# A change to a kernel

A Trainium2 kernel in raw Bass. Each change is traced through the code before it is run; then its result is given, and at the end why.

## The inputs

From the reference program:

~~~python
D_MODEL = 1024
BATCH = 1
SEQ = 256
DEPTH = 1
CHUNK = 64
N_META = 16
Q_BLOCK = 128
ROPE_THETA = 10000.0
NORM_EPS = 1e-6
NEG_INF = -1e30
FOX_HEADS = 8
FOX_HEAD_DIM = 64
DSA_HEADS = 8
Q_RANK = 256
KV_RANK = 128
QK_NOPE_DIM = 64
QK_ROPE_DIM = 32
V_HEAD_DIM = 64
IDX_HEADS = 4
IDX_HEAD_DIM = 64
IDX_ROPE_DIM = 32
IDX_TOPK_MAX = 256
N_EXPERTS = 32
TOP_K = 4
D_EXPERT = D_MODEL
SWIGLU_ALPHA = 1.702
SWIGLU_LIMIT = 7.0
EXPERT_BLOCK = 128
FOX_WIDTH = FOX_HEADS * FOX_HEAD_DIM
DSA_WIDTH = DSA_HEADS * V_HEAD_DIM
IN_SPLITS = (FOX_WIDTH, FOX_WIDTH, FOX_WIDTH, FOX_HEADS, Q_RANK, KV_RANK, QK_ROPE_DIM, IDX_HEAD_DIM, IDX_HEADS, D_MODEL, D_MODEL)
D_IN = sum(IN_SPLITS)
kernel_name = 'hybrid_fox_dsa_moe_meta_layer'
_drawn_inputs = setup_inputs
def setup_inputs(seed: int = 0) -> dict:
    key = jax.random.key(seed)
    ks = jax.random.split(key, 24)
    f32 = jnp.float32
    L = DEPTH
    def nrm(k, shape, scale):
        return jax.random.normal(k, shape, f32) * scale
    def gain(k, shape):
        return 1.0 + 0.02 * jax.random.normal(k, shape, f32)
    return {
        'x': nrm(ks[0], (BATCH, SEQ, D_MODEL), 1.0),
        'meta_tokens': nrm(ks[1], (N_META, D_MODEL), 1.0),
        'norm_mix_g': gain(ks[2], (L, D_MODEL)),
        'w_in': nrm(ks[3], (L, D_MODEL, D_IN), D_MODEL ** -0.5),
        'b_forget': nrm(ks[4], (L, FOX_HEADS), 0.1),
        'q_norm_g': gain(ks[5], (L, Q_RANK)),
        'w_uq': nrm(ks[6], (L, Q_RANK, DSA_HEADS * (QK_NOPE_DIM + QK_ROPE_DIM)), Q_RANK ** -0.5),
        'kv_norm_g': gain(ks[7], (L, KV_RANK)),
        'w_uk': nrm(ks[8], (L, DSA_HEADS, QK_NOPE_DIM, KV_RANK), KV_RANK ** -0.5),
        'w_uv': nrm(ks[9], (L, DSA_HEADS, KV_RANK, V_HEAD_DIM), KV_RANK ** -0.5),
        'w_qidx': nrm(ks[10], (L, Q_RANK, IDX_HEADS * IDX_HEAD_DIM), Q_RANK ** -0.5),
        'kidx_ln_g': gain(ks[11], (L, IDX_HEAD_DIM)),
        'kidx_ln_b': nrm(ks[12], (L, IDX_HEAD_DIM), 0.02),
        'w_branch_a': nrm(ks[13], (L, FOX_WIDTH, D_MODEL), FOX_WIDTH ** -0.5),
        'w_branch_b': nrm(ks[14], (L, DSA_WIDTH, D_MODEL), DSA_WIDTH ** -0.5),
        'w_out': nrm(ks[15], (L, D_MODEL, D_MODEL), D_MODEL ** -0.5),
        'norm_ffn_g': gain(ks[16], (L, D_MODEL)),
        'w_router': nrm(ks[17], (L, D_MODEL, N_EXPERTS), D_MODEL ** -0.5),
        'b_router': nrm(ks[18], (L, N_EXPERTS), 0.01),
        'w_gate_up': nrm(ks[19], (L, N_EXPERTS, D_MODEL, 2 * D_EXPERT), D_MODEL ** -0.5),
        'b_gate_up': nrm(ks[20], (L, N_EXPERTS, 2 * D_EXPERT), 0.01),
        'w_down': nrm(ks[21], (L, N_EXPERTS, D_EXPERT, D_MODEL), D_EXPERT ** -0.5),
        'b_down': nrm(ks[22], (L, N_EXPERTS, D_MODEL), 0.01),
        'norm_final_g': gain(ks[23], (D_MODEL,)),
    }
def setup_inputs(seed=0):
    import zlib
    import numpy as np
    out = dict(_drawn_inputs(seed))
    spreads = {}
    factors = {'kv_norm_g': 3.241, 'b_gate_up': 8.0, 'b_down': 8.0, 'norm_final_g': 2.904}
    for name, (base, spread) in spreads.items():
        noise = np.random.default_rng([zlib.crc32(name.encode()), seed]).standard_normal(out[name].shape)
        drawn = base * np.exp(spread * noise) if base else spread * noise
        out[name] = jnp.asarray(drawn.astype(out[name].dtype))
    for name, factor in factors.items():
        out[name] = (out[name] * factor).astype(out[name].dtype)
    return out
~~~

## The kernel

This version passes the check below. Parts that the changes do not touch are left out, as marked.

~~~python
import concourse.bass as bass
from concourse import mybir
from contextlib import ExitStack
P = 128
D = 1024
SEQ = 256
META = 16
KEYS = META + SEQ
CH = D // P
HEADS = 8
HD = 64
NOPE, ROPE = 64, 32
QK = NOPE + ROPE
QRANK, KVRANK = 256, 128
IH, ID = 4, 64
TOPK_SEL = 64
EXPERTS, TOPK = 32, 4
ARENA = 31800
CAP = 64
PAIRS = EXPERTS // 2
RCOLS = EXPERTS + 2
EPS = 1e-6
NEG = -1e30
RANK0 = 1000.0
TAKEN = -3e38
C_QA, C_KA, C_VA, C_MID = 0, 512, 1024, 1536
MID = 8 + QRANK + KVRANK + ROPE + ID + IH
C_GA = C_MID + MID
C_GB = C_GA + D
D_IN = C_GB + D
M_F, M_CQ, M_CKV, M_KR, M_KI, M_IW = 0, 8, 264, 392, 424, 488
TILES = [(P, META), (P, META + P), (META, 0)]
WIDTH = [META + P, META + 2 * P]
K_ID, K_LT, K_ONE, K_FM, K_CM, K_IOTA, K_COS, K_SIN = 0, 128, 256, 384, 656, 928, 992, 1040
K_THR = 1088
KCOLS = 1092
SLOT = 2048
NSLOT = 8
ESLOT = 16
MIX_LOADS = 24
PAIR_LOADS = 24
UNROLL = 2
TURNS = PAIRS // UNROLL
USES = UNROLL * PAIR_LOADS // ESLOT
LAST_READ = [("mid", 2)] * 2 + [("ka", 1), ("ka", 3), ("qa", 1), ("qa", 3)] + [("va", 2)] * 2 \
    + [("gate", 2 * m + 1) for m in range(8)] + [("ba", 3)] * 2 + [("bb", 3)] * 2 \
    + [None] * 2 + [("out", 1, 1)] * 2
V_MIX, V_FFN, V_Q, V_KV, V_ROWS = 0, 8, 16, 18, 19
def mixer_jobs():
    jobs = ["vec"]
    jobs += [("xT", 0, 0), ("xT", 0, 1), ("mid", 0), ("xT", 1, 0), ("xT", 1, 1), ("mid", 1)]
    jobs += [("xT", 2, 0), ("mid", 2)]
    jobs += [("ka", k) for k in range(4)]
    jobs += [("cqT", 0), ("ckvT", 0)]
    jobs += [("qa", k) for k in range(4)]
    jobs += ["ukT", ("kkT", 0), "FT"]
    jobs += [("q", t, n) for t in range(2) for n in range(2)]
    jobs += [("kc", k) for k in range(4)]
    jobs += [("va", 0)]
    jobs += [("qiT", t) for t in range(2)]
    jobs += [("dots", t, h) for t in range(2) for h in range(IH)]
    jobs += [("va", 1), ("va", 2)]
    jobs += [("qT", t, n) for t in range(2) for n in range(2)]
    jobs += [("vb", t) for t in range(3)]
    items = attention_items()
    for i in range(len(items) + 2):
        if i < len(items):
            jobs.append(("S", i))
        if i >= 2:
            jobs.append(("PT", i - 2))
        if i % 2 == 1 and i < len(items):
            jobs.append(("gate", i // 2))
    jobs += [("ba", m) for m in range(4)]
    jobs += [("bb", m) for m in range(4)]
    jobs += [("out", 0, 0), ("out", 0, 1), ("out", 1, 0), ("out", 1, 1)]
    jobs += [("hT", 0, 0), ("hT", 0, 1), ("hT", 1, 0), ("hT", 1, 1)]
    return jobs
def attention_items():
    return [(b, t, h) for b in range(2) for t in range(2) for h in range(HEADS)]
WARM_UP = 3
ROT = 6
def build(nc, x, meta, w_in, b_forget, w_uq, w_uk, w_uv, w_qidx, kln_g, kln_b, w_a, w_b, w_out,
          norm_mix_g, norm_ffn_g, q_norm_g, kv_norm_g, w_router, b_router, w_gu, b_gu, w_dn, b_dn,
          norm_final_g, consts, out):
    f32, i32 = mybir.dt.float32, mybir.dt.int32
    ALU, ACT, AX = mybir.AluOpType, mybir.ActivationFunctionType, mybir.AxisListType
    JOBS = mixer_jobs()
    JOB = {name: n for n, name in enumerate(JOBS)}
    ITEMS = attention_items()
    ctx = ExitStack()
    with ctx:
        def sb(name, cols, dt=f32):
            return ctx.enter_context(nc.sbuf_tensor(name, [P, cols], dt))
        def sem(name):
            return ctx.enter_context(nc.semaphore(name))
        ring = sb("ring", NSLOT * SLOT)
        kst = sb("kst", KCOLS)
        h1 = sb("h1", 2 * D)
        vraw = sb("vraw", P)
        vT = sb("vT", V_ROWS)
        biasT = sb("biasT", 16 * EXPERTS)
        wr = sb("wr", CH * EXPERTS)
        bfor = sb("bfor", HEADS)
        klng = sb("klng", ID)
        klnb = sb("klnb", ID)
        brt = sb("brt", EXPERTS)
        st = sb("st", 64)
        rk = sb("rk", 8 * EXPERTS)
        gates = sb("gates", 2 * RCOLS)
        rank = sb("rank", 2 * RCOLS)
# ... lines 111 to 115 left out
        def take(n):
            at[0] += n
            assert at[0] <= ARENA, at[0]
            return arena[:, at[0] - n:at[0]]
# ... lines 120 to 124 left out
        mid = take(3 * MID).rearrange("p (t n) -> p t n", t=3)
# ... lines 126 to 172 left out
        braw = arena[0:EXPERTS, at[0]:at[0] + 2 * D]
# ... lines 174 to 187 left out
        ident = kst[:, K_ID:K_ID + P]
# ... lines 189 to 196 left out
        psum = ctx.enter_context(nc.psum_tensor("psum", [P, 8 * 512], f32))
        bank = [psum[:, n * 512:(n + 1) * 512] for n in range(8)]
        def banks(a, b):
            return psum[:, a * 512:b * 512]
        s_x = [sem(f"x_tile{t}_loaded") for t in range(3)]
        s_vec = sem("feature_vectors_loaded")
        s_vec2 = sem("latent_vectors_loaded")
# ... lines 204 to 208 left out
        s_bT = sem("biases_in_sbuf")
# ... lines 210 to 280 left out
        def job_bank(name):
            return bank[JOB[name] % ROT]
        def fill_begin(pe, name):
            n = JOB[name]
            if n >= ROT:
                pe.wait_ge(emptied[n % ROT], n // ROT)
        def fill_end(last, name):
            last.then_inc(filled[JOB[name] % ROT], 1)
        def wait_filled(eng, name):
            eng.wait_ge(filled[JOB[name] % ROT], JOB[name] // ROT + 1)
        def empty_end(last, name):
            last.then_inc(emptied[JOB[name] % ROT], 1)
        def wait_emptied(eng, name):
            eng.wait_ge(emptied[JOB[name] % ROT], JOB[name] // ROT + 1)
        def gate_up_done(eng, turn, u, e):
            k = PAIR_LOADS * u + 8 * e + 7
            eng.wait_ge(slot_used[place(k)], turn * USES + (k // ESLOT + 1))
        def down_done(eng, turn, u):
            k = PAIR_LOADS * u + PAIR_LOADS - 1
            eng.wait_ge(slot_used[place(k)], turn * USES + (k // ESLOT + 1))
        def slot(n):
            return ring[:, (n % NSLOT) * SLOT:(n % NSLOT + 1) * SLOT]
        def place(k):
            return (k + NSLOT) % ESLOT
        def eslot(k):
            n = place(k)
            return ring[:, n * SLOT:(n + 1) * SLOT] if n < NSLOT else more[:, (n - NSLOT) * SLOT:(n - NSLOT + 1) * SLOT]
        w_in_v = w_in[0].rearrange("(c p) n -> p c n", p=P)
        def load(sp, n, dst, src):
            if n >= NSLOT:
                wait_filled(sp, LAST_READ[n - NSLOT])
            sp.dma_start(dst, src).then_inc(slot_loaded[n % NSLOT], 16)
        def in_cols(sp, n, col, width):
            load(sp, n, slot(n)[:, 0:CH * width].rearrange("p (c n) -> p c n", c=CH),
                 w_in_v[:, :, col:col + width])
        def in_rows(sp, n, w, row):
            load(sp, n, slot(n).rearrange("p (k n) -> p k n", k=2),
                 w[0, row:row + 2 * P, :].rearrange("(k p) n -> p k n", p=P))
        def vector_rows(eng, dram, row, rows, loaded):
            eng.dma_start(vraw[row:row + rows, :], dram.rearrange("a (c p) -> (a c) p", p=P)).then_inc(loaded, 16)
        @block.sync
        def _(sp):
# ... lines 323 to 362 left out
            def rest_of_turn(turn, j):
                for kk in range(ESLOT, UNROLL * PAIR_LOADS):
                    sp.wait_ge(slot_used[place(kk)], turn * USES + kk // ESLOT)
                    if kk % PAIR_LOADS == PAIR_LOADS - 2:
                        continue
                    if kk % PAIR_LOADS == PAIR_LOADS - 1:
                        kk -= 1
                    expert_load(j, kk)
            def whole_pass(turn0):
                with sp.Fori(0, TURNS - 1) as j:
                    rest_of_turn(turn0 + j, j)
                    for kk in range(ESLOT):
                        sp.wait_ge(slot_used[place(kk)], (turn0 + j) * USES + USES)
                        expert_load(j + 1, kk)
                rest_of_turn(turn0 + (TURNS - 1), TURNS - 1)
# ... lines 378 to 384 left out
                        wait_filled(sp, job)
                expert_load(0, kk)
            whole_pass(0)
            sp.wait_ge(s_np, 1)
            n_pass = sp.value_load(npi[0:1, 0:1], min_val=1, max_val=SEQ // CAP)
            with sp.If(n_pass > 1):
                with sp.Fori(1, n_pass) as b:
                    for kk in range(ESLOT):
                        sp.wait_ge(slot_used[place(kk)], b * (TURNS * USES))
                        expert_load(0, kk)
                    whole_pass(b * TURNS)
            for t in range(2):
                for n in range(2):
                    sp.wait_ge(s_fin, 2 * t + n + 1)
                    col = slice(n * 512, (n + 1) * 512)
                    sp.dma_start(out[0, t * P:(t + 1) * P, col], fin[:, t, col]).then_inc(s_out, 16)
            sp.wait_ge(s_out, 64)
        @block.gpsimd
        def _(pool):
            nc.gpsimd.memset(st[:], 1.0).then_inc(s_clear, 1)
            nc.gpsimd.memset(mid[:, 2, :], 0.0).then_inc(s_clear, 1)
            vector_rows(pool, q_norm_g, V_Q, 2, s_vec2)
            vector_rows(pool, kv_norm_g, V_KV, 1, s_vec2)
            for dst, src in ((bfor, b_forget), (klng, kln_g), (klnb, kln_b), (brt, b_router)):
                pool.dma_start(dst[:], src.broadcast_to([P, dst.shape[1]])).then_inc(s_late, 16)
            pool.dma_start(kst[:, P:KCOLS], consts[:, P:KCOLS]).then_inc(s_kst, 16)
            pool.dma_start(wuk.rearrange("p (k r) -> p k r", k=4),
                           w_uk[0].rearrange("(k a) n r -> (a n) k r", a=2)).then_inc(s_mixw, 16)
            pool.dma_start(wuv.rearrange("p (h v) -> p h v", h=HEADS),
                           w_uv[0].rearrange("h r v -> r h v")).then_inc(s_mixw, 16)
            pool.dma_start(wq[:, :, 0:768], w_uq[0].rearrange("(c p) n -> p c n", p=P)).then_inc(s_mixw, 16)
            pool.dma_start(wq[:, :, 768:1024], w_qidx[0].rearrange("(c p) n -> p c n", p=P)).then_inc(s_mixw, 16)
            pool.dma_start(wr[:].rearrange("p (c e) -> p c e", c=CH),
                           w_router[0].rearrange("(c p) e -> p c e", p=P)).then_inc(s_wr, 16)
            for t in range(2):
                for n in range(2):
                    wait_filled(pool, ("xT", t, n))
            nc.gpsimd.memset(qaT[HD:HD + 1, :, :], 1.0).then_inc(s_clear, 1)
            wait_emptied(pool, "FT")
            for h in range(HEADS):
                pool.dma_start(kaT[HD:HD + 1, h, :], nF[h:h + 1, :]).then_inc(s_nf, 16)
        @block.scalar
        def _(sc):
            vector_rows(sc, norm_mix_g, V_MIX, CH, s_vec)
            vector_rows(sc, norm_ffn_g, V_FFN, CH, s_vec)
            sc.wait_ge(s_clear, 1)
            sc.activation(st[:, 60:61], st[:, 61:62], ACT.Sqrt)
# ... lines 432 to 437 left out
            def copy_out(name, dst, src):
                wait_filled(sc, name)
                empty_end(sc.activation(dst, src, ACT.Copy), name)
            def strips_out(name, dst, width):
                wait_filled(sc, name)
                for j in range(4):
                    ins = sc.activation(dst[0:META, 2, j * width:(j + 1) * width],
                                        job_bank(name)[32 * j:32 * j + META, 0:width], ACT.Copy)
                empty_end(ins, name)
            for t in range(2):
                copy_out(("mid", t), mid[:, t, :], job_bank(("mid", t))[:, 0:MID])
            sc.wait_ge(s_clear, 2)
            strips_out(("mid", 2), mid, MID // 4)
            sc.wait_ge(s_fz, 1)
            z, e = logf[:, 0, :], logf[:, 1, :]
# ... lines 453 to 457 left out
            for t in range(3):
                wait_emptied(sc, ("mid", t))
            for t in range(2):
                sc.activation(rel[:, 0, 0:QRANK], mid[:, t, M_CQ:M_CQ + QRANK], ACT.Square,
                              accum_out=st[:, 8 + t:9 + t]).then_inc(s_mss, 1)
                sc.wait_ge(s_mss, t + 1)
            for t in range(3):
                sc.activation(rel[:, 0, 0:KVRANK], mid[:, t, M_CKV:M_CKV + KVRANK], ACT.Square,
                              accum_out=st[:, 10 + t:11 + t]).then_inc(s_mss, 1)
                sc.wait_ge(s_mss, t + 3)
            sc.wait_ge(s_mms, 1)
            sc.activation(st[:, 8:16], st[:, 8:16], ACT.Sqrt).then_inc(s_msd, 1)
            def two_heads_out(name, dst, k, width):
                wait_filled(sc, name)
                sc.activation(dst[0:64, 2 * k, :], job_bank(name)[0:64, 0:width], ACT.Copy)
                empty_end(sc.activation(dst[0:64, 2 * k + 1, :], job_bank(name)[64:128, 0:width], ACT.Copy), name)
            for k in range(4):
                two_heads_out(("ka", k), kaT, k, KEYS)
# ... lines 476 to 487 left out
            for n in range(2 * IH):
# ... lines 489 to 493 left out
                ins = sc.activation(rel[:, n % 3, 0:WIDTH[t]], job_bank(name)[:, 0:WIDTH[t]], ACT.Relu,
                                    scale=IH ** -0.5 * ID ** -0.5)
                empty_end(ins, name)
            copy_out(("va", 1), va[:, 1, :], job_bank(("va", 1)))
            strips_out(("va", 2), va, P)
# ... lines 499 to 505 left out
            def output_tile(n):
                sc.wait_ge(s_pv, 4 * n + 4)
                dst = (oaT if n < 2 else obT)[:, :, (n % 2) * P:(n % 2 + 1) * P]
                sc.activation(dst, bank[6 + n % 2].rearrange("p (c k) -> p c k", c=4), ACT.Copy).then_inc(s_on, 1)
            for i, (b, t, h) in enumerate(ITEMS):
                w = WIDTH[t]
# ... lines 512 to 517 left out
                if i % 2 == 1:
                    name = ("gate", i // 2)
                    dst = (gaS if i < 16 else gbS)[:, i // 2 % CH, :]
                    wait_filled(sc, name)
                    empty_end(sc.activation(dst, job_bank(name)[:, 0:SEQ], ACT.Sigmoid), name)
                if i % 8 == 3 and i > 8:
                    output_tile(i // 8 - 1)
            output_tile(3)
            sc.dma_start(braw, b_gu[0]).then_inc(s_bias, 16)
            sc.activation(st[:, 60:61], st[:, 61:62], ACT.Sqrt)
            for t in range(2):
                for n in range(2):
                    wait_emptied(sc, ("out", t, n))
                sc.activation(sg.rearrange("p e n -> p (e n)"), h1[:, t * D:(t + 1) * D], ACT.Square,
                              accum_out=st[:, 20 + t:21 + t]).then_inc(s_hss, 1)
                sc.wait_ge(s_hms, t + 1)
                sc.activation(st[:, 22 + t:23 + t], st[:, 22 + t:23 + t], ACT.Sqrt).then_inc(s_hsd, 1)
                sc.wait_ge(s_hri, t + 1)
                sc.activation(hs[:, t, :], h1[:, t * D:(t + 1) * D], ACT.Copy,
                              scale=st[:, 22 + t:23 + t]).then_inc(s_hs, 1)
            sc.dma_start(bdn, b_dn[0]).then_inc(s_bdn, 16)
            sc.dma_start(gfin, norm_final_g.rearrange("(a n) -> a n", a=1).broadcast_to([P, D])).then_inc(s_gfin, 16)
            for t in range(2):
                sc.wait_ge(s_rmx, t + 1)
                sc.activation(rk[:, 64 + 32 * t:96 + 32 * t], rk[:, 32 * t:32 * t + 32], ACT.Exp,
                              bias=st[:, 24 + t:25 + t]).then_inc(s_rex, 1)
            sc.wait_ge(s_btf, 1)
            sc.activation(biasT[:], bank[2], ACT.Copy).then_inc(s_bT, 1)
            sc.wait_ge(s_np, 1)
            n_pass = sc.value_load(npi[0:1, 0:1], min_val=1, max_val=SEQ // CAP)
            with sc.Fori(0, n_pass) as b:
                with sc.Fori(0, TURNS) as j:
                    turn = sc.snap(b * TURNS + j)
                    for u in range(UNROLL):
                        g = turn * UNROLL + u
                        sc.wait_ge(s_pgf, g + 1)
                        sc.activation(pickgT, bank[0][:, 0:2 * P], ACT.Copy).then_inc(s_pgt, 1)
                        for e in range(2):
                            gate_up_done(sc, turn, u, e)
                            sc.activation(gl[:, e, :], banks(2 + 2 * e, 4 + 2 * e), ACT.Copy).then_inc(s_gl, 1)
                            sc.wait_ge(s_glu, g * 2 + (e + 1))
                            sc.activation(sg[:, e, :], glu[:, e, :], ACT.Sigmoid, scale=1.702).then_inc(s_sig, 1)
                        sc.wait_ge(s_dn0, g + 1)
                        sc.activation(yr[:, 0:512], bank[2], ACT.Copy).then_inc(s_y, 1)
                        down_done(sc, turn, u)
                        sc.activation(yr[:, 512:D], bank[3], ACT.Copy).then_inc(s_y, 1)
            sc.activation(st[:, 60:61], st[:, 61:62], ACT.Sqrt)
            for t in range(2):
                sc.wait_ge(s_acc[t], n_pass * PAIRS)
# ... lines 567 to 571 left out
        def _(dve):
            v = nc.vector
            chain = [0]
            def link(ins):
                chain[0] += 1
                ins.then_inc(s_dch, 1)
                dve.wait_ge(s_dch, chain[0])
            def scaled(dst, src, vec, cols):
                return v.tensor_tensor(dst, src, vec.unsqueeze(2).broadcast_to([P] + cols), ALU.mult)
            def rope4(dst1, dst2, x1, x2, c, s, tmp):
                a, b_, c_, d_ = tmp
                v.tensor_tensor(a, x1, c, ALU.mult)
                v.tensor_tensor(b_, x2, s, ALU.mult)
                v.tensor_tensor(c_, x1, s, ALU.mult)
                link(v.tensor_tensor(d_, x2, c, ALU.mult))
                v.tensor_tensor(dst1, a, b_, ALU.subtract)
                return v.tensor_tensor(dst2, c_, d_, ALU.add)
            def input_scale(t):
                rows = TILES[t][0]
                dve.wait_ge(s_ss, t + 1)
                v.tensor_scalar(st[:, 3 + t:4 + t], st[:, t:t + 1], 1.0 / D, EPS, ALU.mult, ALU.add).then_inc(s_ms, 1)
                dve.wait_ge(s_sd, t + 1)
                link(v.reciprocal(st[:, 3 + t:4 + t], st[:, 3 + t:4 + t]))
                src = h1[:, t * D:(t + 1) * D] if t < 2 else xs[0:META, 2 * D:3 * D]
                v.tensor_scalar(xs[0:rows, t * D:(t + 1) * D], src, st[0:rows, 3 + t:4 + t], None,
                                ALU.mult).then_inc(s_xs, 1)
            def input_features(t):
                rows, col = TILES[t]
                for n in range(2 if t < 2 else 1):
                    name = ("xT", t, n)
                    wait_filled(dve, name)
                    cs = 4 if t < 2 else CH
                    src = job_bank(name)[:, 0:cs * rows].rearrange("p (c k) -> p c k", c=cs)
                    empty_end(scaled(xnT[:, 4 * n:4 * n + cs, col:col + rows], src,
                                     vT[:, V_MIX + 4 * n:V_MIX + 4 * n + cs], [cs, rows]), name)
            dve.wait_ge(s_clear, 1)
            input_scale(0)
            wait_filled(dve, "vec")
            empty_end(v.tensor_copy(vT[:], job_bank("vec")[:, 0:V_ROWS]), "vec")
            wait_emptied(dve, "vec")
            input_features(0)
            for t in (1, 2):
                input_scale(t)
                input_features(t)
            dve.wait_ge(s_late, 64)
            for t in range(3):
                wait_emptied(dve, ("mid", t))
            z = logf[:, 0, :].rearrange("p (t h) -> p t h", t=3)
            v.tensor_tensor(z, mid[:, :, M_F:M_F + HEADS], bfor[:].unsqueeze(1).broadcast_to([P, 3, HEADS]),
                            ALU.add).then_inc(s_fz, 1)
            ki = mid[:, :, M_KI:M_KI + ID]
            kc = kk[:, :, 0:ID]
            link(v.tensor_reduce(st[:, 32:35], ki, AX.X, ALU.add))
            link(v.tensor_scalar(st[:, 32:35], st[:, 32:35], 1.0 / ID, None, ALU.mult))
            link(v.tensor_tensor(kc, ki, st[:, 32:35].unsqueeze(2).broadcast_to([P, 3, ID]), ALU.subtract))
            sqv = sq[:, 0:3 * ID].rearrange("p (t n) -> p t n", t=3)
            link(v.tensor_tensor(sqv, kc, kc, ALU.mult))
            link(v.tensor_reduce(st[:, 13:16], sqv, AX.X, ALU.add))
            dve.wait_ge(s_mss, 5)
            v.tensor_scalar(st[:, 8:10], st[:, 8:10], 1.0 / QRANK, EPS, ALU.mult, ALU.add)
            v.tensor_scalar(st[:, 10:13], st[:, 10:13], 1.0 / KVRANK, EPS, ALU.mult, ALU.add)
            v.tensor_scalar(st[:, 13:16], st[:, 13:16], 1.0 / ID, EPS, ALU.mult, ALU.add).then_inc(s_mms, 1)
            dve.wait_ge(s_fl, 1)
            v.scalar_tensor_tensor(logf[:, 2, :], logf[:, 0, :], 0.0, logf[:, 1, :], ALU.min,
                                   ALU.subtract).then_inc(s_logf, 1)
            dve.wait_ge(s_msd, 1)
            link(v.reciprocal(st[:, 8:16], st[:, 8:16]))
            for t in range(2):
                ins = v.tensor_scalar(mid[:, t, M_CQ:M_CQ + QRANK], mid[:, t, M_CQ:M_CQ + QRANK],
                                      st[:, 8 + t:9 + t], None, ALU.mult)
            ins.then_inc(s_cqn, 1)
            for t in range(3):
                ins = v.tensor_scalar(mid[:, t, M_CKV:M_CKV + KVRANK], mid[:, t, M_CKV:M_CKV + KVRANK],
                                      st[:, 10 + t:11 + t], None, ALU.mult)
            ins.then_inc(s_ckn, 1)
            link(v.tensor_tensor(kc, kc, st[:, 13:16].unsqueeze(2).broadcast_to([P, 3, ID]), ALU.mult))
            link(v.tensor_tensor(kc, kc, klng[:].unsqueeze(1).broadcast_to([P, 3, ID]), ALU.mult))
            link(v.tensor_tensor(kc, kc, klnb[:].unsqueeze(1).broadcast_to([P, 3, ID]), ALU.add))
            link(v.tensor_copy(kk[:, :, ID:ID + ROPE], mid[:, :, M_KR:M_KR + ROPE]))
            dve.wait_ge(s_kst, 16)
            tmp3 = [rt[:, 48 * n:48 * n + 48].rearrange("p (t n) -> p t n", t=3) for n in range(8)]
# ... lines 653 to 656 left out
            wait_filled(dve, ("cqT", 0))
            empty_end(scaled(cqT, job_bank(("cqT", 0))[:].rearrange("p (c k) -> p c k", c=2),
                             vT[:, V_Q:V_Q + 2], [2, SEQ]), ("cqT", 0))
            wait_filled(dve, ("ckvT", 0))
            empty_end(v.tensor_scalar(ckvT, job_bank(("ckvT", 0))[:, 0:KEYS], vT[:, V_KV:V_KV + 1], None,
                                      ALU.mult), ("ckvT", 0))
            wait_filled(dve, ("kkT", 0))
            v.tensor_copy(kiT[0:ID, :], job_bank(("kkT", 0))[0:ID, 0:KEYS])
            empty_end(v.tensor_copy(kcat[NOPE:QK, :, :],
                                    job_bank(("kkT", 0))[ID:ID + ROPE, 0:KEYS].unsqueeze(1)
                                    .broadcast_to([ROPE, HEADS, KEYS])), ("kkT", 0))
            wait_filled(dve, "FT")
            empty_end(v.tensor_scalar(nF[0:HEADS, :], job_bank("FT")[0:HEADS, 0:KEYS], -(HD ** 0.5), None,
                                      ALU.mult), "FT")
            for t in range(2):
# ... lines 672 to 683 left out
            for n in range(2 * IH):
# ... lines 685 to 688 left out
                ins = v.scalar_tensor_tensor(isc[:, t, 0:w], rel[:, n % 3, 0:w],
                                             mid[:, t, M_IW + h:M_IW + h + 1], base, ALU.mult, ALU.add)
                ins.then_inc(s_relu, 1)
                dve.wait_ge(s_relu, n + 1)
# ... lines 693 to 752 left out
            def pick_tile(t, col):
                return v.tensor_tensor(pick[:, t, :].rearrange("p (e j) -> p e j", e=2),
                                       iota.unsqueeze(1).broadcast_to([P, 2, CAP]),
                                       rk3[:, t, col].unsqueeze(2).broadcast_to([P, 2, CAP]), ALU.is_equal)
            def pick_pair(col):
                pick_tile(0, col)
                return pick_tile(1, col)
            def gate_pair(col):
                for t in range(2):
                    ins = v.tensor_tensor(pickg[:, t, :].rearrange("p (e j) -> p e j", e=2),
                                          pick[:, t, :].rearrange("p (e j) -> p e j", e=2),
                                          gt3[:, t, col].unsqueeze(2).broadcast_to([P, 2, CAP]), ALU.mult)
                return ins
            def gathered(n):
                for k in range(2):
                    dve.wait_ge(s_gath, n * 2 + (k + 1))
                    scaled(xg[:, 4 * k:4 * k + 4, :], bank[k].rearrange("p (c j) -> p c j", c=4),
                           vT[:, V_FFN + 4 * k:V_FFN + 4 * k + 4], [4, P]).then_inc(s_xg, 1)
            def add_rows(n):
                for t in range(2):
                    dve.wait_ge(s_sc, n * 2 + (t + 1))
                    half = h1[:, t * D:(t + 1) * D]
                    v.tensor_tensor(half, half, banks(4 + 2 * t, 6 + 2 * t), ALU.add).then_inc(s_acc[t], 1)
# ... lines 776 to 779 left out
            def add_projected(t, n):
                name = ("out", t, n)
                wait_filled(dve, name)
                dst = h1[:, t * D + 512 * n:t * D + 512 * (n + 1)]
                empty_end(v.tensor_tensor(dst, dst, job_bank(name), ALU.add), name)
            def features_out(t, n):
                name = ("hT", t, n)
                wait_filled(dve, name)
                src = job_bank(name).rearrange("p (c k) -> p c k", c=4)
                empty_end(scaled(hT[:, 4 * n:4 * n + 4, t * P:(t + 1) * P], src,
                                 vT[:, V_FFN + 4 * n:V_FFN + 4 * n + 4], [4, P]), name)
            def row_scale(t):
                dve.wait_ge(s_hss, t + 1)
                v.tensor_scalar(st[:, 22 + t:23 + t], st[:, 20 + t:21 + t], 1.0 / D, EPS, ALU.mult,
                                ALU.add).then_inc(s_hms, 1)
                dve.wait_ge(s_hsd, t + 1)
                v.reciprocal(st[:, 22 + t:23 + t], st[:, 22 + t:23 + t]).then_inc(s_hri, 1)
                dve.wait_ge(s_hri, t + 1)
            def choose(t):
                dve.wait_ge(s_rt, t + 1)
                link(v.scalar_tensor_tensor(lg[:, t, :], bank[7 - t][:, 0:EXPERTS], st[:, 22 + t:23 + t],
                                            brt[:], ALU.mult, ALU.add))
                m8 = top8[:, 8 * t:8 * t + 8]
                link(v.max(m8, lg[:, t, :]))
                v.tensor_scalar(st[:, 24 + t:25 + t], m8[:, 0:1], -1.0, None, ALU.mult).then_inc(s_rmx, 1)
                link(v.memset(m8[:, 4:8], 3e38))
                link(v.match_replace(wk[:, 32 * t:32 * t + 32], m8, lg[:, t, :], TAKEN))
                v.tensor_scalar(msk[:, 32 * t:32 * t + 32], wk[:, 32 * t:32 * t + 32], TAKEN / 2, None,
                                ALU.is_lt).then_inc(s_mask, 1)
                dve.wait_ge(s_mask, t + 1)
            def rank_tile(t):
                dve.wait_ge(s_rank, t + 1)
                v.scalar_tensor_tensor(rk3[:, t, 0:EXPERTS], bank[7][:, 64 + 32 * t:96 + 32 * t], RANK0,
                                       msk[:, 32 * t:32 * t + 32], ALU.add, ALU.mult).then_inc(s_rkt, 1)
                dve.wait_ge(s_rkt, t + 1)
                pick_tile(t, slice(0, 2)).then_inc(s_pick0, 1)
# ... lines 816 to 845 left out
            n_pass = dve.value_load(npi[0:1, 0:1], min_val=1, max_val=SEQ // CAP)
            dve.wait_ge(s_bT, 1)
            bias = biasT[:].rearrange("p (m e) -> p m e", e=EXPERTS)
            STEPS = 9
            with dve.Fori(0, n_pass) as b:
                with dve.Fori(0, TURNS) as j:
# ... lines 852 to 854 left out
                    def mlink(ins):
                        step[0] += 1
                        ins.then_inc(s_moe, 1)
                        dve.wait_ge(s_moe, first + step[0])
                    for u in range(UNROLL):
# ... lines 860 to 862 left out
                        v.tensor_copy(which.rearrange("p (e j) -> p e j", e=2),
                                      ident[0:EXPERTS, bass.ds(pair, 2)].unsqueeze(2)
                                      .broadcast_to([EXPERTS, 2, CAP]))
                        mlink(pick_pair(bass.ds(pair + 2, 2)))
                        gate_pair(bass.ds(pair + 2, 2)).then_inc(s_pick, 1)
                        for e in range(2):
                            rows = banks(6, 8).rearrange("p (m j) -> p m j", m=8)
                            def with_bias(dst, src, m):
                                return v.tensor_tensor(
                                    dst.rearrange("p (m j) -> p m j", m=8), src,
                                    bias[:, m:m + 8, bass.ds(pair + e, 1)].broadcast_to([P, 8, CAP]), ALU.add)
# ... lines 874 to 894 left out
            for t in range(2):
                for n in range(2):
                    col = slice(n * 512, (n + 1) * 512)
                    v.scalar_tensor_tensor(fin[:, t, col], h1[:, t * D + n * 512:t * D + (n + 1) * 512],
                                           st[:, 30 + t:31 + t], gfin[:, col], ALU.mult,
                                           ALU.mult).then_inc(s_fin, 1)
        @block.tensor
        def _(pe):
            mm = nc.tensor.matmul
            tr = nc.tensor.transpose
            def loaded(n):
                pe.wait_ge(slot_loaded[n % NSLOT], 16 * (n // NSLOT + 1))
            def used(last, n):
                last.then_inc(slot_used[place(n)], 1)
            def win(n, width=256):
                return slot(n)[:, 0:CH * width].rearrange("p (c n) -> p c n", c=CH)
            pe.wait_ge(s_clear, 2)
            for _ in range(WARM_UP):
                mm(bank[7][:, 0:MID], mid[:, 2, 0:P], mid[:, 2, :], start=True, stop=True)
            pe.wait_ge(s_idn, 16)
            pe.wait_ge(s_vec, 32)
            pe.wait_ge(s_vec2, 32)
            fill_end(tr(job_bank("vec")[:, 0:V_ROWS], vraw[0:V_ROWS, :], ident[0:V_ROWS, 0:V_ROWS]), "vec")
            def input_rows(t):
                rows = TILES[t][0]
                pe.wait_ge(s_xs, t + 1)
                for n in range(2 if t < 2 else 1):
                    name = ("xT", t, n)
                    fill_begin(pe, name)
                    for c in range(4 if t < 2 else CH):
                        ins = tr(job_bank(name)[:, c * rows:(c + 1) * rows],
                                 xs[0:rows, t * D + (4 * n + c) * P:t * D + (4 * n + c + 1) * P],
                                 ident[0:rows, 0:rows])
                    fill_end(ins, name)
            half = MID // 2
            def mid_block(t, s):
                rows, col = TILES[t]
                name = ("mid", t)
                if s == 0:
                    for n in range(2):
                        wait_emptied(pe, ("xT", t, n))
                    fill_begin(pe, name)
                loaded(s)
                for c in range(CH):
                    ins = mm(job_bank(name)[:, s * half:(s + 1) * half], xnT[:, c, col:col + rows],
                             win(s, half)[:, c, :], start=c == 0, stop=c == CH - 1)
                if s == 1:
                    fill_end(ins, name)
            input_rows(0)
            mid_block(0, 0)
            input_rows(1)
            mid_block(0, 1)
            mid_block(1, 0)
            input_rows(2)
            mid_block(1, 1)
            def meta_strips(name, width, weight):
                fill_begin(pe, name)
                chunks = CH if weight(0, 1) is not None else 1
                for c in range(chunks):
                    for j in range(4):
                        lhs = xnT[:, c, 0:META] if chunks > 1 else ckvT[:, 0:META]
                        ins = mm(job_bank(name)[32 * j:32 * j + META, 0:width], lhs, weight(j, c),
                                 start=c == 0, stop=c == chunks - 1)
                fill_end(ins, name)
            q = MID // 4
            wait_emptied(pe, ("xT", 2, 0))
            meta_strips(("mid", 2), q, lambda j, c: win(j // 2, half)[:, c, (j % 2) * q:(j % 2 + 1) * q])
            def feature_major(name, s, k, cols, width):
                fill_begin(pe, name)
                loaded(s)
                for c in range(CH):
                    ins = mm(job_bank(name)[:, 0:width], win(s)[:, c, k * P:(k + 1) * P],
                             xnT[:, c, cols:cols + width], start=c == 0, stop=c == CH - 1)
                fill_end(ins, name)
            for k in range(4):
                feature_major(("ka", k), 2 + k // 2, k % 2, 0, KEYS)
            name = ("cqT", 0)
            fill_begin(pe, name)
            pe.wait_ge(s_cqn, 1)
            for c in range(2):
                for t in range(2):
                    ins = tr(job_bank(name)[:, c * SEQ + t * P:c * SEQ + (t + 1) * P],
                             mid[:, t, M_CQ + c * P:M_CQ + (c + 1) * P], ident)
            fill_end(ins, name)
            name = ("ckvT", 0)
            fill_begin(pe, name)
            pe.wait_ge(s_ckn, 1)
            for t, (rows, col) in enumerate(TILES):
                ins = tr(job_bank(name)[:, col:col + rows], mid[0:rows, t, M_CKV:M_CKV + KVRANK],
                         ident[0:rows, 0:rows])
            fill_end(ins, name)
            for k in range(4):
                feature_major(("qa", k), 4 + k // 2, k % 2, META, SEQ)
            pe.wait_ge(s_kst, 16)
            pe.wait_ge(s_mixw, 64)
            fill_begin(pe, "ukT")
            for k in range(4):
                ins = tr(job_bank("ukT")[:, k * P:(k + 1) * P], wuk[:, k * P:(k + 1) * P], ident)
            fill_end(ins, "ukT")
            name = ("kkT", 0)
            fill_begin(pe, name)
            pe.wait_ge(s_kk, 1)
            for t, (rows, col) in enumerate(TILES):
                ins = tr(job_bank(name)[0:QK, col:col + rows], kk[0:rows, t, :], ident[0:rows, 0:rows])
            fill_end(ins, name)
            fill_begin(pe, "FT")
            pe.wait_ge(s_logf, 1)
            lf = logf[:, 2, :].rearrange("p (t h) -> p t h", t=3)
            FT = job_bank("FT")
            for t, (rows, col) in ((2, TILES[2]), (0, TILES[0]), (1, TILES[1])):
                terms = [(lf[0:rows, t, :], ltri[0:rows, 0:rows]), (lf[0:rows, t, :], ident[0:rows, 0:rows])]
                if t < 2:
                    terms.append((lf[0:META, 2, :], ones[0:META, 0:rows]))
                if t == 1:
                    terms.append((lf[:, 0, :], ones[:, 0:rows]))
                for n, (a, b_) in enumerate(terms):
                    ins = mm(FT[0:HEADS, col:col + rows], a, b_, start=n == 0, stop=n == len(terms) - 1)
            fill_end(ins, "FT")
            wait_emptied(pe, ("cqT", 0))
            for t in range(2):
                for n in range(2):
                    name = ("q", t, n)
                    fill_begin(pe, name)
                    for c in range(2):
                        ins = mm(job_bank(name)[:], cqT[:, c, t * P:(t + 1) * P],
                                 wq[:, c, n * 512:(n + 1) * 512], start=c == 0, stop=c == 1)
                    fill_end(ins, name)
            wait_emptied(pe, ("ckvT", 0))
            wait_emptied(pe, "ukT")
            for k in range(4):
                name = ("kc", k)
                fill_begin(pe, name)
                fill_end(mm(job_bank(name)[:, 0:KEYS], ukT[:, k * P:(k + 1) * P], ckvT, start=True,
                            stop=True), name)
            def fox_values(t):
                name = ("va", t)
                rows, col = TILES[t]
                fill_begin(pe, name)
                for s in range(2):
                    loaded(6 + s)
                    for c in range(CH):
                        ins = mm(job_bank(name)[:, s * 256:(s + 1) * 256], xnT[:, c, col:col + rows],
                                 win(6 + s)[:, c, :], start=c == 0, stop=c == CH - 1)
                fill_end(ins, name)
# ... lines 1039 to 1091 left out
            def transposed(i):
                b, t, h = ITEMS[i]
                name = ("PT", i)
                fill_begin(pe, name)
                pe.wait_ge(s_pn, i + 1)
                for k in range(t + 1):
                    tr(job_bank(name)[:, k * P:(k + 1) * P], pr[:, i % 3, META + k * P:META + (k + 1) * P],
                       ident)
                fill_end(tr(job_bank(name)[0:META, 256:384], pr[:, i % 3, 0:META], ident), name)
# ... lines 1101 to 1132 left out
            for i in range(len(ITEMS) + 3):
# ... lines 1134 to 1141 left out
                if i % 2 == 1 and i < len(ITEMS):
# ... lines 1143 to 1146 left out
                    for c in range(CH):
                        ins = mm(job_bank(name)[:, 0:SEQ], win(8 + m // 2)[:, c, (m % 2) * P:(m % 2 + 1) * P],
                                 xnT[:, c, META:KEYS], start=c == 0, stop=c == CH - 1)
                    fill_end(ins, name)
            for m in range(1, 4):
                branch_block("ba", m)
            for m in range(4):
                branch_block("bb", m)
            def project(t, n, c0, c1):
                name = ("out", t, n)
                if c0 == 0:
                    fill_begin(pe, name)
                for c in range(c0, c1):
                    if t == 0 and n == 0 and c % 2 == 0:
                        pe.wait_ge(s_mg, c // 2 + 1)
                        loaded(20 + c // 2)
                    w = slot(20 + c // 2).rearrange("p (k n) -> p k n", k=2)[:, c % 2, :]
                    ins = mm(job_bank(name), gaS[:, c, t * P:(t + 1) * P], w[:, n * 512:(n + 1) * 512],
                             start=c == 0, stop=c == CH - 1)
                if c1 == CH:
                    fill_end(ins, name)
                return ins
            def residual_features(t, n):
                name = ("hT", t, n)
                fill_begin(pe, name)
                wait_emptied(pe, ("out", t, n))
                for c in range(4):
                    ins = tr(job_bank(name)[:, c * P:(c + 1) * P],
                             h1[:, t * D + (4 * n + c) * P:t * D + (4 * n + c + 1) * P], ident)
                fill_end(ins, name)
            def route(t, n):
                wait_emptied(pe, ("hT", t, n))
                wrv = wr[:].rearrange("p (c e) -> p c e", c=CH)
                for c in range(4 * n, 4 * n + 4):
                    ins = mm(bank[7 - t][:, 0:EXPERTS], hT[:, c, t * P:(t + 1) * P], wrv[:, c, :],
                             start=c == 0, stop=c == CH - 1)
                if n == 1:
                    ins.then_inc(s_rt, 1)
            def gather(k):
                for c in range(4):
                    for t in range(2):
                        ins = mm(bank[k][:, c * P:(c + 1) * P], hs[:, t, (4 * k + c) * P:(4 * k + c + 1) * P],
                                 pick[:, t, :], start=t == 0, stop=t == 1)
                ins.then_inc(s_gath, 1)
            def gather_first(t, k):
                for c in range(4):
                    ins = mm(bank[k][:, c * P:(c + 1) * P], hs[:, t, (4 * k + c) * P:(4 * k + c + 1) * P],
                             pick[:, t, :], start=t == 0 and c == 0, stop=t == 1 and c == 3)
                if t == 1:
                    ins.then_inc(s_gath, 1)
            for t in range(2):
                for n in range(2):
                    ins = project(t, n, 0, 4)
            ins.then_inc(s_half, 1)
            project(0, 0, 4, 8)
            project(0, 1, 4, 6)
            residual_features(0, 0)
            project(0, 1, 6, 8)
            project(1, 0, 4, 6)
            residual_features(0, 1)
            project(1, 0, 6, 8)
            project(1, 1, 4, 6)
            pe.wait_ge(s_wr, 16)
            route(0, 0)
            route(0, 1)
            residual_features(1, 0)
            project(1, 1, 6, 8)
            def bias_features(m0):
                for m in range(m0, m0 + 8):
                    ins = tr(bank[2][:, m * EXPERTS:(m + 1) * EXPERTS], braw[:, m * P:(m + 1) * P],
                             ident[0:EXPERTS, 0:EXPERTS])
                return ins
            last_jobs = {JOB[name] % ROT: name for name in JOBS[-ROT:]}
            pe.wait_ge(s_bias, 16)
            wait_emptied(pe, last_jobs[2])
            bias_features(0)
            pe.wait_ge(s_mask, 1)
            mk = [rk[:, 192 + 32 * t:224 + 32 * t] for t in range(2)]
            rb = bank[7]
            mm(rb[:, 64:96], ltri, mk[0], start=True, stop=True)
            mm(rb[:, 96:160], ones, mk[0].unsqueeze(1).broadcast_to([P, 2, EXPERTS]), start=True,
               stop=False).then_inc(s_rank, 1)
            route(1, 0)
            residual_features(1, 1)
            pe.wait_ge(s_pick0, 1)
            pe.wait_ge(s_hs, 1)
            wait_emptied(pe, last_jobs[0])
            gather_first(0, 0)
            wait_emptied(pe, last_jobs[1])
            route(1, 1)
            gather_first(0, 1)
            pe.wait_ge(s_mask, 2)
            mm(rb[:, 96:128], ltri, mk[1], start=False, stop=False)
            mm(rb[:, 128:160], ones, mk[1], start=False, stop=True).then_inc(s_rank, 1)
            bias_features(8).then_inc(s_btf, 1)
            pe.wait_ge(s_pick0, 2)
# ... lines 1243 to 1247 left out
            for n in range(2, ROT):
                wait_emptied(pe, last_jobs[n])
            def expert_pair(turn, u):
                g = turn * UNROLL + u
                base = PAIR_LOADS * u
                def arrived(k):
                    n = place(base + k)
                    before = MIX_LOADS // NSLOT if n < NSLOT else 0
                    pe.wait_ge(slot_loaded[n], turn * (16 * USES) + 16 * (before + (base + k) // ESLOT + 1))
                def features(e):
                    pe.wait_ge(s_gl, g * 2 + (e + 1))
                    for m in range(CH):
                        ins = tr(bank[6 + m // 4][:, (m % 4) * P:(m % 4 + 1) * P],
                                 gl[:, e, m * P:(m + 1) * P], ident)
                    ins.then_inc(s_tf, 1)
                for e in range(2):
                    for c in range(CH):
                        if e == 0 and c % 4 == 0:
                            pe.wait_ge(s_xg, g * 2 + (c // 4 + 1))
                        if e == 0 and c == 2:
                            pe.wait_ge(s_pick, g + 1)
                            for t in range(2):
                                ins = tr(bank[0][:, t * P:(t + 1) * P], pickg[:, t, :], ident)
                            ins.then_inc(s_pgf, 1)
                        if e == 1 and c == 0:
# ... lines 1273 to 1275 left out
                        for n in range(2):
                            for h in range(2):
                                ins = mm(bank[2 + 2 * e + n][h * CAP:(h + 1) * CAP, :],
                                         xg[:, c, e * CAP:(e + 1) * CAP],
                                         eslot(base + k)[:, h * D + n * 512:h * D + (n + 1) * 512],
# ... lines 1281 to 1284 left out
                        if e == 1 and c == 2:
                            for n in range(2):
                                for h in range(2):
                                    mm(bank[2 + n][h * CAP:(h + 1) * CAP, :],
                                       which[:, h * CAP:(h + 1) * CAP],
                                       bdn[:, n * 512:(n + 1) * 512], start=True, stop=False)
# ... lines 1291 to 1310 left out
                for t in range(2):
# ... lines 1312 to 1315 left out
                    ins.then_inc(s_sc, 1)
            pe.wait_ge(s_bT, 1)
            pe.wait_ge(s_bdn, 16)
            with pe.Fori(0, n_pass) as b:
# ... lines 1320 to 1323 left out
_INS = ['x', 'meta_tokens', 'w_in', 'b_forget', 'w_uq', 'w_uk', 'w_uv', 'w_qidx', 'kidx_ln_g', 'kidx_ln_b',
# ... lines 1325 to 1343 left out
def kernel(**inputs):
# ... lines 1345 to 1350 left out
    for name in _INS:
        a = _np.ascontiguousarray(inputs[name])
        arrays[f"in_{name}"] = a
        aps[name] = nc.dram_tensor(f"in_{name}", a.shape, _mybir.dt.from_np(a.dtype), kind="ExternalInput").ap()
    consts = _constants(_np)
    arrays["consts"] = consts
    aps["consts"] = nc.dram_tensor("consts", consts.shape, _mybir.dt.float32, kind="ExternalInput").ap()
    out = nc.dram_tensor("out", (1, SEQ, D), _mybir.dt.float32, kind="ExternalOutput").ap()
# ... lines 1359 to 1366 left out
~~~

## The check

Each version is built for the chip and then run in the instruction-level simulator with its race detector on. The run must end, and the outputs must be finite and agree with the reference within bounds. A version can fail by a data race, a semaphore race, a deadlock, NaN or inf, wrong values, a read of memory that it has not written, or a refusal by the build. The simulator fills memory that was never written with NaN and refuses most reads of bytes that still belong to an earlier tile. The race detector takes semaphore waits and drains, with what follows from them, as order. Queue order serves between TensorE's matmuls and transposes, except in the row-tile case below; on another engine it does not order a compute instruction's write after an earlier compute instruction's read, whatever the distance. It also counts as data races, when nothing orders them, two engines on one PSUM bank and 32-partition quadrant, reads included; two matmuls from different row tiles of one tiling mode into one bank and quadrant; and two Pool instructions in which different Q7 cores both read or both write the same 16 partitions, the cores being counted from each operand's start partition. A wait on an engine's compute instruction covers its earlier compute instructions. Most reads of SBUF or PSUM bytes last written under another tensor's name are refused, padding included.

## Change 1, to the kernel above

~~~diff
--- before.py
+++ after.py
@@ -46,10 +46,11 @@
     + [("gate", 2 * m + 1) for m in range(8)] + [("ba", 3)] * 2 + [("bb", 3)] * 2 \
     + [None] * 2 + [("out", 1, 1)] * 2
 V_MIX, V_FFN, V_Q, V_KV, V_ROWS = 0, 8, 16, 18, 19
+LATENT = 32
 def mixer_jobs():
     jobs = ["vec"]
     jobs += [("xT", 0, 0), ("xT", 0, 1), ("mid", 0), ("xT", 1, 0), ("xT", 1, 1), ("mid", 1)]
-    jobs += [("xT", 2, 0), ("mid", 2)]
+    jobs += [("xT", 2, 0), ("mid", 2), "vec2"]
     jobs += [("ka", k) for k in range(4)]
     jobs += [("cqT", 0), ("ckvT", 0)]
     jobs += [("qa", k) for k in range(4)]
@@ -403,8 +404,8 @@
         def _(pool):
             nc.gpsimd.memset(st[:], 1.0).then_inc(s_clear, 1)
             nc.gpsimd.memset(mid[:, 2, :], 0.0).then_inc(s_clear, 1)
-            vector_rows(pool, q_norm_g, V_Q, 2, s_vec2)
-            vector_rows(pool, kv_norm_g, V_KV, 1, s_vec2)
+            vector_rows(pool, q_norm_g, LATENT, 2, s_vec2)
+            vector_rows(pool, kv_norm_g, LATENT + V_KV - V_Q, 1, s_vec2)
             for dst, src in ((bfor, b_forget), (klng, kln_g), (klnb, kln_b), (brt, b_router)):
                 pool.dma_start(dst[:], src.broadcast_to([P, dst.shape[1]])).then_inc(s_late, 16)
             pool.dma_start(kst[:, P:KCOLS], consts[:, P:KCOLS]).then_inc(s_kst, 16)
@@ -607,7 +608,7 @@
             dve.wait_ge(s_clear, 1)
             input_scale(0)
             wait_filled(dve, "vec")
-            empty_end(v.tensor_copy(vT[:], job_bank("vec")[:, 0:V_ROWS]), "vec")
+            empty_end(v.tensor_copy(vT[:, 0:V_Q], job_bank("vec")[:, 0:V_Q]), "vec")
             wait_emptied(dve, "vec")
             input_features(0)
             for t in (1, 2):
@@ -619,6 +620,9 @@
             z = logf[:, 0, :].rearrange("p (t h) -> p t h", t=3)
             v.tensor_tensor(z, mid[:, :, M_F:M_F + HEADS], bfor[:].unsqueeze(1).broadcast_to([P, 3, HEADS]),
                             ALU.add).then_inc(s_fz, 1)
+            wait_filled(dve, "vec2")
+            empty_end(v.tensor_copy(vT[:, V_Q:V_ROWS], job_bank("vec2")[:, 0:V_ROWS - V_Q]), "vec2")
+            wait_emptied(dve, "vec2")
             ki = mid[:, :, M_KI:M_KI + ID]
             kc = kk[:, :, 0:ID]
             link(v.tensor_reduce(st[:, 32:35], ki, AX.X, ALU.add))
@@ -913,8 +917,7 @@
                 mm(bank[7][:, 0:MID], mid[:, 2, 0:P], mid[:, 2, :], start=True, stop=True)
             pe.wait_ge(s_idn, 16)
             pe.wait_ge(s_vec, 32)
-            pe.wait_ge(s_vec2, 32)
-            fill_end(tr(job_bank("vec")[:, 0:V_ROWS], vraw[0:V_ROWS, :], ident[0:V_ROWS, 0:V_ROWS]), "vec")
+            fill_end(tr(job_bank("vec")[:, 0:V_Q], vraw[0:V_Q, :], ident[0:V_Q, 0:V_Q]), "vec")
             def input_rows(t):
                 rows = TILES[t][0]
                 pe.wait_ge(s_xs, t + 1)
@@ -959,6 +962,11 @@
             q = MID // 4
             wait_emptied(pe, ("xT", 2, 0))
             meta_strips(("mid", 2), q, lambda j, c: win(j // 2, half)[:, c, (j % 2) * q:(j % 2 + 1) * q])
+            n = V_ROWS - V_Q
+            pe.wait_ge(s_vec2, 32)
+            fill_begin(pe, "vec2")
+            fill_end(tr(job_bank("vec2")[:, 0:n], vraw[LATENT:LATENT + n, :],
+                        ident[LATENT:LATENT + n, LATENT:LATENT + n]), "vec2")
             def feature_major(name, s, k, cols, width):
                 fill_begin(pe, name)
                 loaded(s)
~~~

### Trace

1. The hunks, in order.
 - `LATENT = 32`: a new constant, used as a partition of `vraw` and of `ident`.
 - `mixer_jobs`: "vec2" is inserted after ("mid", 2). Every later job number, and so its bank `JOB % ROT` and its count `JOB // ROT`, moves by one.
 - Pool: the q_norm rows go to vraw[32:34] and the kv_norm row to vraw[32+18-16] = vraw[34:35], both on `s_vec2`.
 - DVE "vec": the copy shrinks to vT[:, 0:16].
 - DVE after `z`: waits for "vec2", copies 3 columns to vT[:, 16:19], empties, waits.
 - PE "vec": the transpose shrinks to 16 rows and the `s_vec2` wait goes.
 - PE after the meta strips: waits `s_vec2` >= 32, then transposes vraw[32:35] with ident[32:35, 32:35] into the "vec2" bank.

2. Are the bytes of the two transposes written first? "vec" reads vraw[0:16]: rows 0..7 and 8..15 come from the two Activation-queue DMAs on `s_vec`, and `pe.wait_ge(s_vec, 32)` remains. "vec2" reads rows 32, 33 and 34: two DMAs of 16 each, and `pe.wait_ge(s_vec2, 32)` needs both in full. The Trainium skill's DMA page says that only the full increment means all data landed; 32 is the full sum of the only two DMAs on this semaphore. Closed.

3. Are the operands legal? Input [3, 128] and identity [3, 3] both start at partition 32, a row-tile boundary, and the output is [128, 3] from partition 0. The diagonal block of the identity at 32:35 is itself an identity. It lies in kst columns 0:128; `pe.wait_ge(s_idn, 16)` stands earlier on PE, while the Pool load writes columns 128 and up. Closed.

4. Can the row tile at 32 collide with another row tile in its bank? Job numbers: vec 0, xT00 1, xT01 2, mid0 3, xT10 4, xT11 5, mid1 6, xT20 7, mid2 8, vec2 9. Bank 9 % 6 = 3. Its earlier user is mid0, and `fill_begin` waits emptied[3] >= 1, which ACT's copy of mid0 gives. The next user is job 15: ka 10-13, cqT 14, ckvT 15; it waits emptied[3] >= 2, which is DVE's copy of "vec2". All are ordered by semaphores, against PE and between DVE and ACT alike.

5. Is vT[:, 16:19] read before DVE writes it? Its readers are the cqT and ckvT `scaled`/`tensor_scalar` lines, later on DVE. `wait_emptied(dve, "vec2")` waits for the copy's own completion. vT[:, 0:16] feeds V_MIX and V_FFN, covered by `wait_emptied(dve, "vec")`. Closed.

6. Can the new DVE wait block the early part? PE reaches "vec2" after the mid2 strips, needing xT20 emptied and `s_vec2`. DVE reaches its wait after `input_features(2)`, `s_late` and the mid empties, none of which needs "vec2". Emptying mid2 needs ACT's strips, which need `s_clear` 2 and filled mid2. No cycle there.

7. The shift of all later jobs: most uses go through `job_bank`, `fill_begin` and `wait_filled`, which follow the number. Where is a bank a literal? The tail uses bank[2] for `bias_features`, bank[0] and bank[1] for `gather_first`, and guards them with `last_jobs = {JOB[name] % ROT: name for name in JOBS[-ROT:]}`. The names behind those keys move, so the count has to be formed.

8. Count before the change: vec 1; first input group 7; xT20, mid2 9; ka 13; cqT, ckvT 15; qa 19; ukT, kkT, FT 22; q 26; kc 30; va0 31; qiT 33; dots 41; va1, va2 43; qT 47; vb 50. Attention: 32 S, 32 PT and 16 gates make 80, total 130. ba 134, bb 138, out 142, hT 146.
 The last six are numbers 140 to 145: out(1,0) in bank 2, out(1,1) 3, hT(0,0) 4, hT(0,1) 5, hT(1,0) 0, hT(1,1) 1. So `last_jobs[2]` was out(1,0), which PE has filled before the bias transposes; `last_jobs[0]` and `[1]` were hT(1,0) and hT(1,1).

9. After the change there are 147 jobs, the last six being 141 to 146: out(1,0) in bank 3, out(1,1) 4, hT(0,0) 5, hT(0,1) 0, hT(1,0) 1, hT(1,1) 146 % 6 = 2. So `last_jobs[2]` is now ("hT", 1, 1).

10. PE queue at the tail, in printed order: `residual_features(1, 0)`, `project(1, 1, 6, 8)`, `pe.wait_ge(s_bias, 16)`, `wait_emptied(pe, last_jobs[2])`, `bias_features(0)`, the rank matmuls, `route(1, 0)`, and only then `residual_features(1, 1)`.
 The wait now asks emptied[2] >= 146 // 6 + 1 = 25. Bank 2's jobs are 2, 8, ..., 140, 146: 25 in all. Job 140 is out(0,1), and through it the count reaches 24. The 25th increment is `features_out(1, 1)`'s `empty_end`, behind `wait_filled(dve, ("hT", 1, 1))`, and that fill is made by `residual_features(1, 1)`, later on the same PE queue.
 Can anything else raise emptied[2]? `empty_end` is keyed by job and no later job exists. PE therefore waits for its own later instruction, on every schedule.

11. Does another wait fail before this one? Each `fill_begin` asks only for the job six numbers earlier. hT(1,0), 145, asks for 139, out(0,0); out(1,1), 142, asks for 136, a bb job. Both are drained by then. Lines of `scores`, `values` and `branch_block` are left out; if they use job names as the printed code does they follow the shift, and nothing printed shows a fault there.

12. Two of the remaining places: `wait_emptied(pe, last_jobs[0])` would now be hT(0,1) and `[1]` hT(1,0), both filled earlier, so they could be met. They lie behind the stalled wait.

13. Weighing: the new transpose, its rows and its bank are sound. The job shift makes PE's wait ahead of `bias_features(0)` depend on hT(1,1), which PE fills later. That is certain and independent of timing, and no race or bad read is seen before it. The forecast is a deadlock.

Verdict before the run: it deadlocks (chance of passing: 3 in 100).

### Result

The version deadlocked.

~~~text
DeadlockException: Deadlock detected!
simulate(): machine quiescent with 47 timeline(s) still parked — deadlock:
  core 0 I-1331: parked on SemWait { wait: SyncWait { sync_type: semaphore, id: 185, ant_name: Some("h_mean_square_ready"), wait_mode: sem_ge_imm, wait_value: Some(2), wait_reg: None }, receive_overhead_ns: 8 }
  core 0 I-2075: parked on SemWait { wait: SyncWait { sync_type: semaphore, id: 191, ant_name: Some("ranks_counted"), wait_mode: sem_ge_imm, wait_value: Some(1), wait_reg: None }, receive_overhead_ns: 7 }
  core 0 I-3474: parked on SemWait { wait: SyncWait { sync_type: semaphore, id: 156, ant_name: Some("bank2_emptied"), wait_mode: sem_ge_imm, wait_value: Some(25), wait_reg: None }, receive_overhead_ns: 29 }
[cut]
~~~

## Trying a fix

Step 10 found this fault: `bank2_emptied` parked at 25 is PE's `wait_emptied(pe, last_jobs[2])`, job 146. `ranks_counted` 1 and `h_mean_square_ready` 2 likely park DVE and ACT downstream; the list is cut. The bias transposes need a bank drained earlier: bank 3, whose last job is out(1,0).

~~~diff
--- before.py
+++ after.py
@@ -544,5 +544,5 @@
                               bias=st[:, 24 + t:25 + t]).then_inc(s_rex, 1)
             sc.wait_ge(s_btf, 1)
-            sc.activation(biasT[:], bank[2], ACT.Copy).then_inc(s_bT, 1)
+            sc.activation(biasT[:], bank[3], ACT.Copy).then_inc(s_bT, 1)
             sc.wait_ge(s_np, 1)
             n_pass = sc.value_load(npi[0:1, 0:1], min_val=1, max_val=SEQ // CAP)
@@ -1222,10 +1222,10 @@
             def bias_features(m0):
                 for m in range(m0, m0 + 8):
-                    ins = tr(bank[2][:, m * EXPERTS:(m + 1) * EXPERTS], braw[:, m * P:(m + 1) * P],
+                    ins = tr(bank[3][:, m * EXPERTS:(m + 1) * EXPERTS], braw[:, m * P:(m + 1) * P],
                              ident[0:EXPERTS, 0:EXPERTS])
                 return ins
             last_jobs = {JOB[name] % ROT: name for name in JOBS[-ROT:]}
             pe.wait_ge(s_bias, 16)
-            wait_emptied(pe, last_jobs[2])
+            wait_emptied(pe, last_jobs[3])
             bias_features(0)
             pe.wait_ge(s_mask, 1)
~~~

The wait becomes `bank3_emptied` >= 141 // 6 + 1 = 24, for out(1,0), which `project(1, 0, 6, 8)` has already filled. Banks 0 and 1 end with hT(0,1) and hT(1,0), both filled before their gathers. Bank 2 is awaited before the expert loop, and `s_bT` protects bank 3 until ACT has copied the biases. The remaining risk is a literal bank in a left-out line, or a fault in the middle that the stall hid; neither seems likely. Chance of passing: 87 in 100.

The patched version passed the check.

The run confirms the wait on ("out", 1, 0), job 141, and the move of the biases to bank 3; the patched version was not run on a chip. The patch cures the fault: PE waits for the same job as before the change, and neither the latent vectors' late transpose nor an overlap is given up. The three changed lines, in two hunks, ran only together. The literal `bank[3]` stays tied to the job count. The guess that no left-out line names a conflicting bank held.

## Why change 1 failed

The rule: PE issues its stream in order and a semaphore wait blocks it, so a wait that only a later PE instruction can lead to being met never ends. Before the change, `last_jobs[2]` named a job that PE had already filled.

Moving the biases matters too: `residual_features(1, 1)` writes all 512 columns of bank 2.

A chip would hang too (not run): the Trainium skill's "Debugging Trainium Hangs" lists unsatisfiable semaphore waits as a cause.

The trace in hindsight. The forecast of a deadlock was right, by the real cause. Step 10 decided it, on the count of steps 8 and 9. One false phrase, in step 1: "its count `JOB // ROT`, moves by one" for every later job. The count rises only where the bank wraps from 5 to 0; ("ka", 0) goes from 9 to 10 and its count stays 1. Step 7 listed bank[2] for `bias_features` but left out its reader, `sc.activation(biasT[:], bank[2], ACT.Copy)`, which the patched version moves as well. Step 11 rested on left-out lines of `scores`, `values` and `branch_block`; the first result shows that PE got as far as the tail's bank 2 wait, and the patched version passed. No second fault showed.

To carry over. When a job is inserted into a list that assigns banks by job number modulo the bank count, recompute which job every literal bank number and every table keyed by bank now names, and check that no wait depends on an instruction that stands later in the waiting engine's own queue, be it directly or through another engine.
